# A change to a kernel

A Trainium2 kernel in Tile for eight cores. Each change is traced through the code before it is run; then its result is given, and at the end why.

## The inputs

From the reference program:

~~~python
D_MODEL = 2048
BATCH = 1
SEQ = 512
DEPTH = 1
GRID_W = 64
HEAD_DIM = 128
MIX_WIDTH = D_MODEL
NA_WIDTH = MIX_WIDTH // 2
DA_WIDTH = MIX_WIDTH - NA_WIDTH
NA_HEADS = NA_WIDTH // HEAD_DIM
DA_HEADS = DA_WIDTH // HEAD_DIM
DA_QK_DIM = HEAD_DIM // 2
NA_WIN_ROWS_MAX = 8
NA_WIN_COLS = 16
T5_BUCKETS = 32
T5_MAX_DIST = 128
D_FF = -(-8 * D_MODEL // (3 * 256)) * 256
Q_BLOCK = 128
EPS = 1e-6
PROJ_WIDTH = 3 * NA_WIDTH + 2 * DA_HEADS * 2 * DA_QK_DIM + DA_WIDTH
kernel_name = "hybrid_na_diffattn_adaln_block"
_drawn_inputs = setup_float32
def setup_float32(seed: int = 0) -> dict:
    key = jax.random.key(0)
    ks = jax.random.split(key, 20)
    f32 = jnp.float32
    D = D_MODEL
    nrm = lambda k, shape, s: jax.random.normal(k, shape, f32) * s
    return {
        "x": nrm(ks[0], (BATCH, SEQ, D), 1.0),
        "c": nrm(ks[1], (BATCH, D), 1.0),
        "w_ada": nrm(ks[2], (DEPTH, D, 6 * D), 0.5 * D ** -0.5),
        "b_ada": nrm(ks[3], (DEPTH, 6 * D), 0.01),
        "norm1_g": 1.0 + nrm(ks[4], (DEPTH, D), 0.02),
        "w_in": nrm(ks[5], (DEPTH, D, PROJ_WIDTH), D ** -0.5),
        "na_rpb": nrm(ks[6], (DEPTH, NA_HEADS, 2 * NA_WIN_ROWS_MAX - 1, 2 * NA_WIN_COLS - 1), 0.5),
        "na_out_g": 1.0 + nrm(ks[7], (DEPTH, NA_WIDTH), 0.02),
        "da_lambda": nrm(ks[8], (DEPTH, 4, DA_QK_DIM), 0.1),
        "da_subln_g": 1.0 + nrm(ks[9], (DEPTH, HEAD_DIM), 0.02),
        "t5_table": nrm(ks[10], (T5_BUCKETS, DA_HEADS), 0.5),
        "w_out": nrm(ks[11], (DEPTH, MIX_WIDTH, D), MIX_WIDTH ** -0.5),
        "norm2_g": 1.0 + nrm(ks[12], (DEPTH, D), 0.02),
        "w_gate": nrm(ks[13], (DEPTH, D, D_FF), D ** -0.5),
        "w_up": nrm(ks[14], (DEPTH, D, D_FF), D ** -0.5),
        "w_down": nrm(ks[15], (DEPTH, D_FF, D), D_FF ** -0.5),
        "final_g": 1.0 + nrm(ks[16], (D,), 0.02),
    }
def setup_float32(seed=0):
    import zlib
    import numpy as np
    out = dict(_drawn_inputs(seed))
    spreads = {}
    factors = {'b_ada': 3.978,
     'norm1_g': 8.0,
     'na_out_g': 8.0,
     'da_lambda': 5.745,
     'da_subln_g': 8.0,
     't5_table': 2.825,
     'norm2_g': 8.0,
     'final_g': 2.906}
    for name, (base, spread) in spreads.items():
        noise = np.random.default_rng([zlib.crc32(name.encode()), seed]).standard_normal(out[name].shape)
        drawn = base * np.exp(spread * noise) if base else spread * noise
        out[name] = __import__('jax').numpy.asarray(drawn.astype(out[name].dtype))
    for name, factor in factors.items():
        out[name] = (out[name] * factor).astype(out[name].dtype)
    return out
def setup_inputs():
    return {k: jnp.asarray(v).astype(jnp.bfloat16) for k, v in setup_float32(0).items()}
~~~

## The kernel

This version passes the check below. Parts that the changes do not touch are left out, as marked.

~~~python
import concourse.bass as bass
from concourse import mybir
BF = mybir.dt.bfloat16
HF = mybir.dt.float16
F32 = mybir.dt.float32
AF = mybir.ActivationFunctionType
OP = mybir.AluOpType
AX = mybir.AxisListType
EPS = 1e-6
NEG = -1.0e30
ALL = ("core_a", "core_b", "hbm")
T5_STARTS = [(-511, 15), (-90, 14), (-63, 13), (-45, 12), (-31, 11), (-22, 10), (-15, 9), (-11, 8),
             (-7, 7), (-6, 6), (-5, 5), (-4, 4), (-3, 3), (-2, 2), (-1, 1), (0, 0), (1, 17), (2, 18),
             (3, 19), (4, 20), (5, 21), (6, 22), (7, 23), (8, 24), (12, 25), (16, 26), (23, 27),
             (32, 28), (46, 29), (64, 30), (91, 31), (512, -1)]
def input_shard_spec():
    return {
        "na_rpb": (None, ALL, None, None),
        "na_out_g": (None, ALL),
        "t5_table": (None, ALL),
        "w_out": (None, None, ALL),
        "norm2_g": (None, ALL),
        "w_gate": (None, None, ALL),
        "w_up": (None, None, ALL),
        "w_down": (None, None, ALL),
        "final_g": (ALL,),
    }
def kernel(tc, ins, outs):
    nc = tc.nc
    V, S, G, T, Y = nc.vector, nc.scalar, nc.gpsimd, nc.tensor, nc.sync
# ... lines 31 to 33 left out
    def dep(a, b, sync=True):
        if not sync:
            return
        tc.add_manual_dep(a.ins, b.ins.name, mybir.DependencyInfo(
            mybir.DependencyClass.Sync if sync else mybir.DependencyClass.NoSync,
            mybir.DependencyReason.DATA), reason="order")
    queue = []
    def load(dst, src, depth=4, after=None):
        i = Y.dma_start(out=dst, in_=src)
        if len(queue) >= depth:
            dep(i, queue[-depth])
        if after is not None:
            dep(i, after)
        queue.append(i)
        return i
    PEo = tc.manual_schedule()
    with (tc.sbuf_pool(name="sb", bufs=1) as sb,
          tc.psum_pool(name="ps", bufs=1) as ps,
          tc.tile_pool(name="dr", bufs=1, space=bass.MemoryType.DRAM) as dr,
          PEo):
        NB = {"pj": 3, "sc": 2, "tr": 2, "mi": 1}
        def bank(shape, dt, name, tag="mi"):
            return ps.tile(shape, dt, name=name, tag=tag, bufs=NB[tag])
        MA = sb.tile([128, 8, 2], F32, name="MA")
        MB = sb.tile([128, 8, 2], F32, name="MB")
        M2 = sb.tile([128, 8, 4], F32, name="M2")
        ODA = sb.tile([128, 8, 512], BF, name="ODA", tag="r6", bufs=2)
        ONA = sb.tile([128, 8, 512], BF, name="ONA", tag="r6", bufs=2)
        SNA = sb.tile([128, 8, 4], F32, name="SNA")
        X2R = sb.tile([128, 2, 8, 2, 256], BF, name="X2R", tag="r7", bufs=1)
        S2R = sb.tile([128, 2, 8, 2], F32, name="S2R")
        arena = sb.tile([128, 12736], BF, name="arena", tag="r5", bufs=1)
        apos = [0]
        def at(n, dt=HF):
            o = apos[0]
            apos[0] += n
            assert apos[0] <= 12736
            return arena[:, o:o + n].bitcast(dt)
        with tc.collective(replica_groups=cores, sems=14, stream="one",
                           shared_outs=[MA[:], MB[:], M2[:], ODA[:], ONA[:], SNA[:], X2R[:], S2R[:]]) as c1:
            nhalf = sb.tile([128, 1], F32, name="nhalf")
            V.memset(nhalf[:], -0.5)
            def pw(dst, src):
                n = dst.shape[1]
                e = nhalf[:] if n == 1 else nhalf[:].to_broadcast([128, n])
                G.tensor_tensor(out=dst, in0=src, in1=e, op=OP.pow)
            def rsqrt_eps(dst, src, scale=1.0):
                V.tensor_scalar(out=dst, in0=src, scalar1=scale, scalar2=EPS, op0=OP.mult, op1=OP.add)
                pw(dst, dst)
            def gather(cc, k, dst, src, pat="R p f -> S p R f"):
                inc = cc.remote_dma_broadcast_einops(dst, src, remote_sem=cc.sems[k], repeat=pat)
                cc.wait_inc(cc.sems[k], inc, acquire=[dst])
            cg = sb.tile([32, 128], BF, name="cg")
            S.dma_start(out=cg[0:16, :], in_=ins["c"][0].rearrange("(k p) -> k p", p=128))
            S.dma_start(out=cg[16:32, :], in_=ins["norm1_g"][0].rearrange("(k p) -> k p", p=128))
            trow = sb.tile([1, 32], BF, name="trow")
            S.dma_start(out=trow[:], in_=ins["t5_table"][:, :].rearrange("a b -> b a"))
            rp = sb.tile([15, 31], BF, name="rp")
# ... lines 92 to 94 left out
            brow = sb.tile([2, 256], BF, name="brow")
            brow2 = sb.tile([4, 256], BF, name="brow2")
            ad1 = [sb.tile([128, 16, 256], BF, name=f"ad1{s}", tag="r4", bufs=2) for s in range(2)]
            winv = ins["w_in"][0].rearrange("(k p) f -> p k f", p=128)
            SEG = [3072, 4096, 5120, 0, 1024, 2048]
            wi = sb.tile([128, 16, 6, 128], BF, name="wi", tag="r1", bufs=1)
            def load_wi(k0, k1, segs):
                for s in segs:
                    load(wi[:, k0:k1, s, :], winv[:, k0:k1, bass.ds(pid * 128 + SEG[s], 128)])
            def load_ad1(s):
                for h in range(2):
                    load(ad1[s][:, 8 * h:8 * h + 8], wav[:, 8 * h:8 * h + 8, bass.ds(poff + 1024 * s, 256)])
            xa = sb.tile([128, 4, 2048], BF, name="xa", tag="r2", bufs=2)
            xn = sb.tile([128, 4, 2048], HF, name="xn", tag="r2", bufs=2)
# ... lines 109 to 119 left out
            lamt = sb.tile([128, 4, 64], BF, name="lamt")
            Y.dma_start(out=lamt[:].rearrange("p a b -> p (a b)"),
                        in_=ins["da_lambda"][:, :, :].rearrange("o a b -> o (a b)").to_broadcast([128, 256]))
            grow = sb.tile([4, 128], BF, name="grow")
# ... lines 124 to 131 left out
            xo = sb.tile([128, 4, 256], BF, name="xo", tag="xo")
            load(xo[:], xv[:, :, bass.ds(pid * 256, 256)])
            ad2 = [sb.tile([128, 16, 512], BF, name="ad2a", tag="ffa"), sb.tile([128, 16, 256], BF, name="ad2b", tag="ffb")]
            def load_ad2(t, j, s):
                for h in range(2):
                    load(t[:, 8 * h:8 * h + 8, 256 * j:256 * j + 256], wav[:, 8 * h:8 * h + 8, bass.ds(pid * 256 + 2048 * s, 256)])
# ... lines 138 to 140 left out
            onesb = sb.tile([128, 128], BF, name="onesb")
            V.memset(onesb[:], 1.0)
            ident = sb.tile([128, 128], BF, name="ident")
            G.affine_select(out=ident[:], in_=onesb[:], pattern=[[-1, 128]], compare_op=OP.is_equal, fill=0.0,
                            base=0, channel_multiplier=1)
            id16 = sb.tile([128, 128], HF, name="id16")
            V.tensor_copy(out=id16[:], in_=ident[:])
            flip = sb.tile([128, 128], BF, name="flip")
            G.affine_select(out=flip[:], in_=onesb[:], pattern=[[1, 128]], compare_op=OP.is_equal, fill=0.0,
                            base=-127, channel_multiplier=1)
            onef = sb.tile([128, 1], F32, name="onef")
            V.memset(onef[:], 1.0)
            dias = {}
            def spread_a(nm, parts, scale, n):
                sums = sb.tile([128, n], F32, name="su" + nm)
                V.tensor_reduce(out=sums[:], in_=parts, axis=AX.X, op=OP.add)
                rsqrt_eps(sums[:], sums[:], scale=scale)
                dia = sb.tile([128, n, 128], F32, name="di" + nm, tag="dia", bufs=1)
                for i in range(n):
                    V.tensor_scalar(out=dia[:, i], in0=ident[:], scalar1=sums[:, i:i + 1], scalar2=None, op0=OP.mult)
                dias[nm] = dia
            def spread_b(nm, n):
                pb_ = bank([128, n, 128], F32, "pb" + nm, "tr")
                for i in range(n):
                    T.matmul(pb_[:, i], lhsT=onef[:].to_broadcast([128, 128]), rhs=dias[nm][:, i], start=True, stop=True)
                return pb_[:].rearrange("p a b -> p (a b)")
            def colsum(dst, sq_, n):
                for i in range(n):
                    for j in range(len(sq_)):
                        T.matmul(dst[:, i:i + 1], lhsT=sq_[j][:, 128 * i:128 * i + 128], rhs=onesb[:, 0:1],
                                 start=(j == 0), stop=(j == len(sq_) - 1))
            pc = bank([128, 32], BF, "pc")
            T.transpose(pc[:], cg[:], ident[0:32, 0:32])
            ec = sb.tile([128, 16], F32, name="ec")
# ... lines 175 to 177 left out
            cs = sb.tile([128, 16], HF, name="cs")
            V.tensor_tensor(out=cs[:], in0=pc[:, 0:16], in1=ec[:], op=OP.mult)
            gn1 = sb.tile([128, 16], F32, name="gn1")
            V.tensor_copy(out=gn1[:], in_=pc[:, 16:32])
            def gemv(dst, w, c0, br, bs, bh):
                for k in range(16):
                    T.matmul(dst, lhsT=w[:, k, c0:c0 + 128], rhs=cs[:, k:k + 1], start=(k == 0), stop=False)
                T.matmul(dst, lhsT=br[:, 128 * bh:128 * bh + 128], rhs=ident[0:br.shape[0], bs:bs + 1], start=False, stop=True)
            Fr = sb.tile([1, 1024], BF, name="Fr", tag="row", bufs=1)
# ... lines 187 to 189 left out
            PB = sb.tile([15, 48], BF, name="PB")
            V.memset(PB[:], NEG)
            V.tensor_copy(out=PB[:, 15:31], in_=rp[:, 7:23])
            Fd = dr.tile([1, 1024], BF, name="Fd")
            Pd = dr.tile([15, 48], BF, name="Pd")
            EB = dr.tile([16, 15, 32], BF, name="EB")
            EA = dr.tile([2, 8, 15, 16], BF, name="EA")
# ... lines 197 to 199 left out
            BB = at(256, BF)
            BA = at(128, BF)
            pda, rda, eb, ea, fda = Pd[:], ins["na_rpb"][0, 0], EB[:], EA[:], Fd[:]
            def tables(n):
                if n == 0:
                    G.dma_start(out=Fd[:], in_=Fr[:])
                    G.dma_start(out=Pd[:], in_=PB[:])
                    for h in range(2):
                        G.dma_start(out=EA[h], in_=bass.AP(rda.tensor, rda.offset + 8 - 8 * h, [[1, 8], [31, 15], [1, 16]]))
                elif n == 1:
                    G.dma_start(out=W5, in_=bass.AP(fda.tensor, fda.offset, [[1, 128], [1, 896]]))
                    G.dma_start(out=EB[:], in_=bass.AP(pda.tensor, pda.offset, [[1, 16], [48, 15], [1, 32]]))
                    for h in range(2):
                        G.dma_start(out=tA[64 * h:64 * h + 64].rearrange("p a b -> p (a b)"),
                                    in_=bass.AP(ea.tensor, ea.offset + (1 - h) * 8 * 240, [[16, 8], [240, 8], [1, 128]]))
                else:
                    for h in range(2):
                        G.dma_start(out=tB[64 * h:64 * h + 64].rearrange("p a b -> p (a b)"),
                                    in_=bass.AP(eb.tensor, eb.offset + h * 8 * 480, [[32, 8], [480, 8], [1, 256]]))
            a1 = sb.tile([128, 16], F32, name="a1")
            def mod1(s):
                M = (MA, MB)[s]
                pm = bank([128, 2], F32, f"pm{s}")
                for h in range(2):
                    gemv(pm[:, h:h + 1], ad1[s], 128 * h, brow, s, h)
                mp = sb.tile([128, 2], F32, name=f"mp{s}")
                V.tensor_copy(out=mp[:], in_=pm[:])
                gather(c1, s, M[:], mp[:])
            def modulate(s):
                M = (MA, MB)[s]
                V.scalar_tensor_tensor(out=a1[:, 8 * s:8 * s + 8], in0=M[:, 4:8, :].rearrange("p a b -> p (a b)"), scalar=1.0,
                                       in1=gn1[:, 8 * s:8 * s + 8], op0=OP.add, op1=OP.mult)
                for k in range(8):
                    kt = 8 * s + k
                    sh = M[:, k // 2, (k % 2):(k % 2) + 1]
                    if k % 4 == 3:
                        S.activation(xT[:, kt], xT[:, kt], AF.Identity, scale=a1[:, kt:kt + 1], bias=sh)
                    else:
                        V.tensor_scalar(out=xT[:, kt], in0=xT[:, kt], scalar1=a1[:, kt:kt + 1], scalar2=sh,
                                        op0=OP.mult, op1=OP.add)
            mod1(0)
            xT = sb.tile([128, 16, 512], HF, name="xT", tag="r3", bufs=1)
            ms = sb.tile([128, 4, 2], F32, name="ms")
            rx = sb.tile([128, 4], F32, name="rx")
            CA = 1280
            def x_stat(t):
                S.activation(xn[:, t, 0:CA], xa[:, t, 0:CA], AF.Square, scale=2048.0 ** -0.5, accum_out=ms[:, t, 0:1])
                V.tensor_tensor_reduce(out=xn[:, t, CA:2048], in0=xa[:, t, CA:2048], in1=xa[:, t, CA:2048],
                                       scale=1.0 / 2048, scalar=0.0, op0=OP.mult, op1=OP.add, accum_out=ms[:, t, 1:2])
            def x_rs(t):
                V.tensor_scalar(out=rx[:, t:t + 1], in0=ms[:, t, 0:1], scalar1=ms[:, t, 1:2], scalar2=EPS, op0=OP.add, op1=OP.add)
                pw(rx[:, t:t + 1], rx[:, t:t + 1])
            def x_tr(t):
                V.tensor_scalar(out=xn[:, t], in0=xa[:, t], scalar1=rx[:, t:t + 1], scalar2=None, op0=OP.mult)
                for h in range(2):
                    pt = bank([128, 8, 128], HF, f"pt{t}{h}", (("tr", "sc"), ("tr", "sc"), ("pj", "pj"), ("pj", "mi"))[t][h])
                    for k in range(8):
                        T.transpose(pt[:, k], xn[:, t, (8 * h + k) * 128:(8 * h + k + 1) * 128], id16[:])
                    xp.append(pt)
            def x_ev(t):
                V.tensor_copy(out=xT[:, 0:8, 128 * t:128 * t + 128], in_=xp[2 * t][:])
                S.copy(out=xT[:, 8:16, 128 * t:128 * t + 128], in_=xp[2 * t + 1][:])
            xp = []
            x_stat(0)
# ... lines 264 to 276 left out
            x_ev(2)
            tables(0)
            x_ev(3)
            modulate(0)
            mod1(1)
            modulate(1)
            tables(1)
            tables(2)
            hT = xT
            wo = sb.tile([128, 16, 256], BF, name="wo", tag="r4", bufs=2)
            wov = ins["w_out"][0].rearrange("(k p) f -> p k f", p=128)
            for h in (1, 0):
                load(wo[:, 8 * h:8 * h + 8], wov[:, 8 * h:8 * h + 8])
            gu = [sb.tile([128, 5, 1408], BF, name=f"gu{q}", tag="r2", bufs=2) for q in range(2)]
            gu.append(sb.tile([128, 6, 1408], BF, name="gu2", tag="r1", bufs=1))
            wgv = ins["w_gate"][0].rearrange("(k p) f -> p k f", p=128)
            wuv = ins["w_up"][0].rearrange("(k p) f -> p k f", p=128)
            def load_gu(q, k0, n, depth):
                k = 5 * q + k0
                load(gu[q][:, k0:k0 + n, 0:704], wgv[:, k:k + n], depth)
                load(gu[q][:, k0:k0 + n, 704:1408], wuv[:, k:k + n], depth)
            for q in range(2):
                load_gu(q, 0, 2, 4)
                load_gu(q, 2, 3, 4)
            G.tensor_copy(out=BB.rearrange("p (h r c) -> p h r c", r=8, c=8), in_=tB.rearrange("p r (h c) -> p h r c", c=8))
            G.tensor_copy(out=BA.rearrange("p (h r c) -> p h r c", r=8, c=8), in_=tA.rearrange("p r (h c) -> p h r c", c=8))
            lm = sb.tile([128, 2, 64], F32, name="lm", tag="f1", bufs=3)
            lr = sb.tile([128, 2], F32, name="lr")
            V.tensor_tensor(out=lm[:], in0=lamt[:, 0:4:2], in1=lamt[:, 1:4:2], op=OP.mult)
            V.tensor_reduce(out=lr[:], in_=lm[:], axis=AX.X, op=OP.add)
            le = sb.tile([128, 2], F32, name="le")
            S.activation(le[:], lr[:], AF.Exp)
            nlam = sb.tile([128, 1], F32, name="nlam")
            V.scalar_tensor_tensor(out=nlam[:], in0=le[:, 1:2], scalar=0.2, in1=le[:, 0:1], op0=OP.subtract, op1=OP.subtract)
            pqd, pkd = bank([128, 512], F32, "pqd", "pj"), bank([128, 512], F32, "pkd", "pj")
            pvd = bank([128, 4, 128], F32, "pvd", "pj")
            first = None
            for k in range(16):
                T.matmul(pqd[:], lhsT=wi[:, k, 0], rhs=hT[:, k], start=(k == 0), stop=(k == 15))
                T.matmul(pkd[:], lhsT=wi[:, k, 1], rhs=hT[:, k], start=(k == 0), stop=(k == 15))
                for t in range(4):
                    m = T.matmul(pvd[:, t], lhsT=hT[:, k, 128 * t:128 * t + 128], rhs=wi[:, k, 2], start=(k == 0 and t == 0),
                                 stop=(k == 15), skip_group_check=True)
                    if first is None:
                        first = m
                    elif k == 0:
                        dep(m, first, False)
            qd = at(512)
            kd = at(512)
            vd = at(512).rearrange("p (a b) -> p a b", a=4)
            S.activation(qd, pqd[:], AF.Copy, scale=0.125)
            V.tensor_copy(out=kd, in_=pkd[:])
            S.copy(out=vd, in_=pvd[:])
            pg = bank([128, 4], F32, "pg")
            T.matmul(pg[:], lhsT=grow[:], rhs=ident[0:4, 0:4], start=True, stop=True)
            gcol = sb.tile([128, 4], F32, name="gcol")
            V.tensor_copy(out=gcol[:], in_=pg[:])
            g08 = sb.tile([128, 1], F32, name="g08")
            V.tensor_scalar(out=g08[:], in0=gcol[:, 3:4], scalar1=0.8, scalar2=None, op0=OP.mult)
            aT = at(2048).rearrange("p (a b) -> p a b", a=4)
            pbuf = [[at(512) for _ in range(2)] for _ in range(2)]
            dg = [at(256).rearrange("p (a b) -> p a b", a=2) for _ in range(2)]
            od = sb.tile([128, 512], BF, name="od")
            nmx = sb.tile([128, 4, 2], F32, name="nmx")
            sm = sb.tile([128, 4, 2], F32, name="sm")
            rs = sb.tile([128, 4, 2], F32, name="rs")
            def da_scores(qt):
                for m in range(2):
                    s_ = bank([128, 512], F32, f"sd{qt}{m}", "sc")
                    T.matmul(s_[:], lhsT=qd[64 * m:64 * m + 64, 128 * qt:128 * qt + 128], rhs=kd[64 * m:64 * m + 64, :],
                             start=True, stop=False)
                    T.matmul(s_[:], lhsT=flip[:], rhs=W5[:, 384 - 128 * qt:896 - 128 * qt], start=False, stop=True)
                    V.tensor_reduce(out=nmx[:, qt, m:m + 1], in_=s_[:], axis=AX.X, op=OP.max, negate=True)
                    S.activation(pbuf[m][qt % 2], s_[:], AF.Exp, bias=nmx[:, qt, m:m + 1], accum_out=sm[:, qt, m:m + 1])
            def da_diag(qt):
                V.reciprocal(out=rs[:, qt], in_=sm[:, qt])
                V.tensor_tensor(out=rs[:, qt, 1:2], in0=rs[:, qt, 1:2], in1=nlam[:], op=OP.mult)
                d = dg[qt % 2]
                for m in range(2):
                    V.tensor_scalar(out=d[:, m], in0=id16[:], scalar1=rs[:, qt, m:m + 1], scalar2=None, op0=OP.mult)
            def da_mix(qt):
                d = dg[qt % 2]
                pt = bank([128, 4, 128], F32, f"ptd{qt}", "tr")
                first = None
                for k in range(4):
                    for m in range(2):
                        a = T.matmul(pt[:, k], lhsT=pbuf[m][qt % 2][:, 128 * k:128 * k + 128], rhs=d[:, m],
                                     start=(k == 0 and m == 0), stop=(m == 1), skip_group_check=True)
                        if first is None:
                            first = a
                        elif m == 0:
                            dep(a, first, False)
                V.tensor_copy(out=aT[:, :, 128 * qt:128 * qt + 128], in_=pt[:])
            obuf = [at(128) for _ in range(2)]
            ssd = sb.tile([128, 4], F32, name="ssd")
            obs = {}
            pos = {}
            def da_out(qt):
                po = bank([128, 128], F32, f"po{qt}", "mi")
                for k in range(4):
                    T.matmul(po[:], lhsT=aT[:, k, 128 * qt:128 * qt + 128], rhs=vd[:, k], start=(k == 0), stop=(k == 3))
                S.activation(obuf[qt % 2], po[:], AF.Square, scale=128.0 ** -0.5, accum_out=ssd[:, qt:qt + 1])
                rsqrt_eps(ssd[:, qt:qt + 1], ssd[:, qt:qt + 1])
                pos[qt] = po
            def da_fin(qt):
                ob = obuf[qt % 2]
                V.tensor_scalar(out=ob, in0=pos[qt][:], scalar1=ssd[:, qt:qt + 1], scalar2=None, op0=OP.mult)
                pt = bank([128, 128], HF, f"pto{qt}", "tr")
                T.transpose(pt[:], ob, id16[:])
                V.tensor_scalar(out=od[:, 128 * qt:128 * qt + 128], in0=pt[:], scalar1=g08[:, 0:1], scalar2=None, op0=OP.mult)
            pqn, pkn = bank([128, 512], F32, "pqn", "pj"), bank([128, 512], F32, "pkn", "pj")
            pvn = bank([128, 512], F32, "pvn", "pj")
            kn_ = [0]
            def nk(n):
                for k in range(kn_[0], kn_[0] + n):
                    for p, s in ((pqn, 3), (pkn, 4), (pvn, 5)):
                        T.matmul(p[:], lhsT=wi[:, k, s], rhs=hT[:, k], start=(k == 0), stop=(k == 15))
                kn_[0] += n
            nk(1)
            da_scores(0)
            nk(3)
            for qt in range(4):
                da_diag(qt)
                da_mix(qt)
                if qt > 0:
                    da_fin(qt - 1)
                if qt == 2:
                    gather(c1, 3, ODA[:, :, 0:256], od[:, 0:256])
                if qt < 3:
                    da_scores(qt + 1)
# ... lines 407 to 411 left out
            kn = at(512)
            vn = at(512).rearrange("p (a b) -> p a b", a=4)
            vnT = at(512)
            S.activation(qn.rearrange("p (h r c) -> p h r c", h=8, r=8), pqn[:].rearrange("p (r h c) -> p h r c", r=8, h=8),
                         AF.Copy, scale=128.0 ** -0.5)
            V.tensor_copy(out=kn.rearrange("p (h r c) -> p h r c", h=8, r=8),
                          in_=pkn[:].rearrange("p (r h c) -> p h r c", r=8, h=8))
            S.copy(out=vnT.rearrange("p (h r c) -> p h r c", h=8, r=8), in_=pvn[:].rearrange("p (r h c) -> p h r c", r=8, h=8))
            da_fin(3)
            gather(c1, 4, ODA[:, :, 256:512], od[:, 256:512])
            nmn = sb.tile([128, 4], F32, name="nmn")
            smn = sb.tile([128, 4], F32, name="smn")
            rsn = sb.tile([128, 4], F32, name="rsn")
            pon = bank([128, 512], F32, "pon", "pj")
            load_gu(2, 0, 2, 3)
            load_gu(2, 2, 2, 3)
            load_gu(2, 4, 2, 3)
            gfb = sb.tile([128, 256], BF, name="gfb")
            Y.dma_start(out=gfb[:], in_=ins["final_g"][:].rearrange("(o f) -> o f", o=1).to_broadcast([128, 256]))
            wd = [sb.tile([128, 11, 256], BF, name=f"wd{q}", tag=("r4" if q < 2 else "r6"), bufs=2) for q in range(4)]
            wdv = ins["w_down"][0]
            def load_wd(q):
                for R in (2 * q, 2 * q + 1):
                    z = R % 2
                    load(wd[q][:, 5 * z:5 * z + 5], wdv[704 * R:704 * R + 640].rearrange("(i p) f -> p i f", p=128))
                    load(wd[q][64 * z:64 * z + 64, 10], wdv[704 * R + 640:704 * R + 704])
            load_wd(0)
            pnb = [at(256) for _ in range(4)]
            pTn = [at(256).rearrange("p (a b) -> p a b", a=2) for _ in range(4)]
            dgn = [at(128) for _ in range(4)]
            def na_scores(j):
                w = 128 if j == 0 else 256
                s_ = bank([128, 256], F32, f"sn{j}", ("sc", "sc", "mi", "pj")[j])
                if j == 0:
                    T.matmul(s_[0:64, 0:128], lhsT=qn[:, 0:64], rhs=kn[:, 0:128], start=True, stop=False)
                    T.matmul(s_[64:128, 0:128], lhsT=qn[:, 448:512], rhs=kn[:, 384:512], start=True, stop=False)
                    T.matmul(s_[0:64, 0:128], lhsT=flip[:, 0:64], rhs=BA, start=False, stop=True)
                    T.matmul(s_[64:128, 0:128], lhsT=flip[:, 64:128], rhs=BA, start=False, stop=True)
                else:
                    T.matmul(s_[:], lhsT=qn[:, 128 * j - 64:128 * j + 64], rhs=kn[:, 128 * j - 128:128 * j + 128],
                             start=True, stop=False)
                    T.matmul(s_[:], lhsT=flip[:], rhs=BB, start=False, stop=True)
                V.tensor_reduce(out=nmn[:, j:j + 1], in_=s_[:, 0:w], axis=AX.X, op=OP.max, negate=True)
                S.activation(pnb[j][:, 0:w], s_[:, 0:w], AF.Exp, bias=nmn[:, j:j + 1], accum_out=smn[:, j:j + 1])
            def na_diag(j):
                V.reciprocal(out=rsn[:, j:j + 1], in_=smn[:, j:j + 1])
                V.tensor_scalar(out=dgn[j], in0=id16[:], scalar1=rsn[:, j:j + 1], scalar2=None, op0=OP.mult)
            def na_mix(j):
                w = 128 if j == 0 else 256
                pt = bank([128, 2, 128], F32, f"ptn{j}", "tr")
                for b in range(w // 128):
                    T.matmul(pt[:, b], lhsT=pnb[j][:, 128 * b:128 * b + 128], rhs=dgn[j], start=True, stop=True)
                V.tensor_copy(out=pTn[j][:, 0:w // 128], in_=pt[:, 0:w // 128])
            sqn = sb.tile([128, 512], BF, name="sqn", tag="sq", bufs=2)
            def na_out(j):
                pT = pTn[j]
                if j == 0:
                    T.matmul(pon[:, 0:64], lhsT=vn[:, 0], rhs=pT[:, 0, 0:64], start=True, stop=True)
                    T.matmul(pon[:, 448:512], lhsT=vn[:, 3], rhs=pT[:, 0, 64:128], start=True, stop=True)
                    sl = [slice(0, 64), slice(448, 512)]
                else:
                    for b in range(2):
                        T.matmul(pon[:, 128 * j - 64:128 * j + 64], lhsT=vn[:, j - 1 + b], rhs=pT[:, b],
                                 start=(b == 0), stop=(b == 1))
                    sl = [slice(128 * j - 64, 128 * j + 64)]
                for z in sl:
                    S.activation(sqn[:, z], pon[:, z], AF.Square)
            pm2 = bank([128, 6], F32, "pm2", "pj")
            g1c = sb.tile([128, 2], F32, name="g1c")
            m2p = sb.tile([128, 4], F32, name="m2p")
            xTo = sb.tile([128, 2, 512], BF, name="xTo")
            def mod2(i):
                a, j, bs = ((0, 0, 2), (0, 1, 4), (1, 0, 3))[i]
                for h in range(2):
                    gemv(pm2[:, 2 * i + h:2 * i + h + 1], ad2[a], 256 * j + 128 * h, brow2, bs - 2, h)
            def mod2_done():
                V.tensor_copy(out=g1c[:], in_=pm2[:, 0:2])
                V.scalar_tensor_tensor(out=m2p[:, 0:2], in0=pm2[:, 2:4], scalar=1.0, in1=gcol[:, 0:2], op0=OP.add, op1=OP.mult)
                V.tensor_copy(out=m2p[:, 2:4], in_=pm2[:, 4:6])
            xos = {}
            def xown_pe(j):
                pt = bank([128, 4, 128], BF, f"pxo{j}", "sc")
                for t in range(4):
                    T.transpose(pt[:, t], xo[:, t, 128 * j:128 * j + 128], ident[:])
                xos[j] = pt
            def xown_ev(j):
                pt = xos[j]
                V.tensor_copy(out=xTo[:, j], in_=pt[:].rearrange("p a b -> p (a b)"))
            base = sb.tile([128, 2, 512], F32, name="base", tag="k4")
            def da_base(th, j):
                pd = bank([128, 256], F32, f"pmd{th}{j}", "pj")
                for R in range(8):
                    T.matmul(pd[:], lhsT=wo[:, 8 + R, 128 * j:128 * j + 128], rhs=ODA[:, R, 256 * th:256 * th + 256],
                             start=(R == 0), stop=(R == 7))
                V.scalar_tensor_tensor(out=base[:, j, 256 * th:256 * th + 256], in0=pd[:], scalar=g1c[:, j:j + 1],
                                       in1=xTo[:, j, 256 * th:256 * th + 256], op0=OP.mult, op1=OP.add)
            mod2(0)
            na_scores(0)
            na_scores(1)
            na_diag(0)
            na_scores(2)
            na_diag(1)
            na_scores(3)
            pvt = bank([128, 4, 128], HF, "pvt", "tr")
            for b in range(4):
                T.transpose(pvt[:, b], vnT[:, 128 * b:128 * b + 128], id16[:])
            na_mix(0)
            na_diag(2)
            S.copy(out=vn, in_=pvt[:])
            na_mix(1)
            na_diag(3)
            na_mix(2)
            na_out(0)
            na_out(1)
            na_mix(3)
            na_out(2)
            na_out(3)
            onp = sb.tile([128, 512], BF, name="onp")
            pn_nat = pon[:].rearrange("p (h r c) -> p r h c", h=8, r=8)
            on_nat = onp[:].rearrange("p (r h c) -> p r h c", r=8, h=8)
            V.tensor_scalar(out=on_nat[:, 0:4], in0=pn_nat[:, 0:4], scalar1=gcol[:, 2:3], scalar2=None, op0=OP.mult)
            S.activation(on_nat[:, 4:8], pn_nat[:, 4:8], AF.Copy, scale=gcol[:, 2:3])
            gather(c1, 5, ONA[:, :, 0:256], onp[:, 0:256])
            xown_pe(0)
            psn = bank([128, 4], F32, "psn", "tr")
            colsum(psn, [sqn[:]], 4)
            snc = sb.tile([128, 4], F32, name="snc")
            V.tensor_copy(out=snc[:], in_=psn[:])
            gather(c1, 7, SNA[:], snc[:])
            gather(c1, 6, ONA[:, :, 256:512], onp[:, 256:512])
            xown_ev(0)
            mod2(1)
            mod2(2)
            xown_pe(1)
            mod2_done()
            gather(c1, 2, M2[:], m2p[:])
            xown_ev(1)
            da_base(0, 0)
            da_base(0, 1)
            ad2c = sb.tile([128, 16, 256], BF, name="ad2c", tag="ffb")
            load_ad2(ad2c, 0, 5)
            spread_a("n", SNA[:].rearrange("p r t -> p t r"), 1.0 / 1024, 4)
            da_base(1, 0)
            da_base(1, 1)
            x2p = sb.tile([128, 2, 2, 256], BF, name="x2p")
            sqx = [sb.tile([128, 2, 256], BF, name=f"sqx{th}", tag="sq", bufs=2) for th in range(2)]
            x2ps = {}
            def na_proj(th, j):
                pd = bank([128, 256], F32, f"pmn{th}{j}", "pj")
                for R in range(8):
                    T.matmul(pd[:], lhsT=wo[:, R, 128 * j:128 * j + 128], rhs=ONA[:, R, 256 * th:256 * th + 256],
                             start=(R == 0), stop=(R == 7))
                x2ps[th, j] = pd
            def x2_make(th, j):
                t_ = sb.tile([128, 256], F32, name=f"tm{th}{j}", tag="f1", bufs=3)
                V.scalar_tensor_tensor(out=t_[:], in0=x2ps[th, j][:], scalar=g1c[:, j:j + 1],
                                       in1=rn[:, 256 * th:256 * th + 256], op0=OP.mult, op1=OP.mult)
                V.tensor_tensor(out=x2p[:, th, j], in0=t_[:], in1=base[:, j, 256 * th:256 * th + 256], op=OP.add)
                gather(c1, 8 + 2 * th + j, X2R[:, th, :, j], x2p[:, th, j])
                S.activation(sqx[th][:, j], x2p[:, th, j], AF.Square)
            def x2_sums(th):
                psx = bank([128, 2], F32, f"psx{th}", "tr")
                colsum(psx, [sqx[th][:, 0], sqx[th][:, 1]], 2)
                sxc = sb.tile([128, 2], F32, name=f"sxc{th}")
                V.tensor_copy(out=sxc[:], in_=psx[:])
                gather(c1, 12 + th, S2R[:, th], sxc[:])
            na_proj(0, 0)
            na_proj(0, 1)
            pbn = spread_b("n", 4).rearrange("p (h r c) -> p r h c", h=8, r=8)
            rn = sb.tile([128, 512], F32, name="rn")
            rn_nat = rn[:].rearrange("p (r h c) -> p r h c", r=8, h=8)
            S.copy(out=rn_nat[:, 0:4], in_=pbn[:, 0:4])
            V.tensor_copy(out=rn_nat[:, 4:8], in_=pbn[:, 4:8])
            x2_make(0, 0)
            x2_make(0, 1)
            na_proj(1, 0)
            x2_make(1, 0)
            na_proj(1, 1)
            x2_sums(0)
            x2_make(1, 1)
            pg2 = bank([128, 256], F32, "pg2")
            for k in range(8):
                T.matmul(pg2[:], lhsT=cs[:, k:k + 1].to_broadcast([128, 128]), rhs=ad2c[:, k], start=(k == 0), stop=False)
            x2_sums(1)
            for k in range(8, 16):
                T.matmul(pg2[:], lhsT=cs[:, k:k + 1].to_broadcast([128, 128]), rhs=ad2c[:, k], start=False, stop=False)
            T.matmul(pg2[:], lhsT=ident[0:4, 3:4].to_broadcast([4, 128]), rhs=brow2[:], start=False, stop=True)
            g2b = sb.tile([128, 256], F32, name="g2b")
            V.tensor_copy(out=g2b[:], in_=pg2[:])
            for q in range(1, 4):
                load_wd(q)
            sdum = sb.tile([128, 1], F32, name="sdum")
            S.activation(sdum[:], onef[:], AF.Silu)
            spread_a("x0", S2R[:, 0].rearrange("p r t -> p t r"), 1.0 / 2048, 2)
            pbx0 = spread_b("x0", 2)
            r2s = [sb.tile([128, 256], HF, name=f"r2b{th}") for th in range(2)]
            V.tensor_copy(out=r2s[0][:], in_=pbx0)
            x2t = sb.tile([128, 4, 256], BF, name="x2t", tag="xo")
            def x2_tok(t):
                pt = bank([128, 2, 128], BF, f"px{t}", "tr")
                for j in range(2):
                    T.transpose(pt[:, j], x2p[:, t // 2, j, 128 * (t % 2):128 * (t % 2) + 128], ident[:])
                V.tensor_copy(out=x2t[:, t], in_=pt[:].rearrange("p a b -> p (a b)"))
        FFa = [sb.tile([128, 4, 8, 256], BF, name="FFa0", tag="ffa")]
        FFb = [sb.tile([128, 17, 256], BF, name="FFb0", tag="ffb")]
        FF1 = sb.tile([128, 49, 256], BF, name="FF1", tag="r5", bufs=1)
        FFa.append(FF1[:, 0:32].rearrange("p (i r) f -> p i r f", i=4))
        FFb.append(FF1[:, 32:49])
        with tc.collective(replica_groups=cores, sems=12, stream="one", shared_outs=[FFa[0][:], FFb[0][:], FF1[:]]) as c2:
            h2 = sb.tile([128, 16, 512], BF, name="h2", tag="r3", bufs=1)
            KO = list(range(0, 16, 2)) + list(range(1, 16, 2))
            def make_h2(th):
                r2 = r2s[th]
                for k in KO:
                    t_ = sb.tile([128, 256], BF, name=f"ht{th}{k}", tag="ht", bufs=3)
                    V.tensor_tensor(out=t_[:], in0=X2R[:, th, k // 2, k % 2], in1=r2[:], op=OP.mult)
                    if (k // 2) % 2 == 0:
                        S.activation(h2[:, k, 256 * th:256 * th + 256], t_[:], AF.Identity,
                                     scale=M2[:, k // 2, k % 2:k % 2 + 1], bias=M2[:, k // 2, 2 + k % 2:3 + k % 2])
                    else:
                        V.tensor_scalar(out=h2[:, k, 256 * th:256 * th + 256], in0=t_[:],
                                        scalar1=M2[:, k // 2, k % 2:k % 2 + 1], scalar2=M2[:, k // 2, 2 + k % 2:3 + k % 2],
                                        op0=OP.mult, op1=OP.add)
            def mm(pt, th, i, k):
                w = gu[min(k // 5, 2)][:, k - 5 * min(k // 5, 2)]
                r = h2[:, k, 256 * th:256 * th + 256]
                if i < 5:
                    a = T.matmul(pt[:, 0], lhsT=w[:, 128 * i:128 * i + 128], rhs=r, start=(k == KO[0]), stop=(k == KO[-1]))
                    b = T.matmul(pt[:, 1], lhsT=w[:, 704 + 128 * i:832 + 128 * i], rhs=r, start=False, stop=(k == KO[-1]),
                                 skip_group_check=True)
                    if k == KO[0]:
                        dep(b, a, False)
                else:
                    T.matmul(pt[:, 0], lhsT=gu5[:, k], rhs=r,
                             start=(k == KO[0]), stop=(k == KO[-1]))
            def finish_ff(cc, k, pt, th, i):
                n = 128 if i < 5 else 64
                s_ = sb.tile([128, 256], BF, name=f"sl{th}{i}", tag="sl", bufs=2)
                S.activation(s_[0:n], pt[0:n, 0], AF.Silu)
                f_ = sb.tile([128, 256], BF, name=f"fp{th}{i}", tag="fp", bufs=2)
# ... lines 652 to 654 left out
                else:
                    u_ = sb.tile([64, 256], F32, name=f"u{th}", tag="f1", bufs=3)
# ... lines 657 to 663 left out
            gu5 = sb.tile([128, 16, 128], BF, name="gu5", tag="k4")
# ... lines 665 to 679 left out
            def rest(th, i):
                pt = bank([128, 2, 256], F32, f"gu{th}{i}", "sc" if i % 2 == 0 else "pj")
                for k in KO:
                    mm(pt, th, i, k)
                finish_ff(c2, 6 * th + i, pt, th, i)
# ... lines 685 to 690 left out
        FIN = sb.tile([128, 4, 8, 129], F32, name="FIN", tag="r7", bufs=1)
        ot = sb.tile([128, 4, 2048], BF, name="ot", tag="r3", bufs=1)
        with tc.collective(replica_groups=cores, sems=4, stream="one", shared_outs=[FIN[:]]) as c3:
            for t in range(4):
# ... lines 695 to 704 left out
                t_ = sb.tile([128, 256], F32, name=f"t1{t}", tag="f1", bufs=3)
                V.tensor_tensor(out=t_[:], in0=pd[:], in1=g2b[:], op=OP.mult)
                x3 = sb.tile([128, 256], F32, name=f"x3{t}", tag="f1", bufs=3)
                V.tensor_tensor(out=x3[:], in0=t_[:], in1=x2t[:, t], op=OP.add)
                fp = sb.tile([128, 129], F32, name=f"fin{t}", tag="fin", bufs=2)
# ... lines 710 to 712 left out
                ss = sb.tile([128, 1], F32, name=f"ss{t}")
                V.tensor_reduce(out=ss[:], in_=FIN[:, t, :, 128:129], axis=AX.XY, op=OP.add)
                rf = sb.tile([128, 1], F32, name=f"rf{t}")
# ... lines 716 to 720 left out
~~~

## The check

Each version is built for the chip and then run in the instruction-level simulator with its race detector on. The run must end, and the outputs must be finite and agree with the reference within bounds. A version can fail by a data race, a semaphore race, a deadlock, NaN or inf, wrong values, a read of memory that it has not written, or a refusal by the build. The simulator fills memory that was never written with NaN and refuses most reads of bytes that still belong to an earlier tile. Tile gives a tile its slot at its first write; tiles of one tag take their slots in the order in which the code first writes them, while other ready work may be reordered; a deadlock over slots is found when the kernel is built. The race detector takes semaphore waits and drains, with what follows from them, as order. Queue order serves between TensorE's matmuls and transposes, except in the row-tile case below; on another engine it does not order a compute instruction's write after an earlier compute instruction's read, whatever the distance. It also counts as data races, when nothing orders them, two engines on one PSUM bank and 32-partition quadrant, reads included; two matmuls from different row tiles of one tiling mode into one bank and quadrant; and two Pool instructions in which different Q7 cores both read or both write the same 16 partitions, the cores being counted from each operand's start partition. A wait on an engine's compute instruction covers its earlier compute instructions. Most reads of SBUF or PSUM bytes last written under another tensor's name are refused, padding included.

## Change 1, to the kernel above

~~~diff
--- before.py
+++ after.py
@@ -252,7 +252,7 @@
             def x_tr(t):
                 V.tensor_scalar(out=xn[:, t], in0=xa[:, t], scalar1=rx[:, t:t + 1], scalar2=None, op0=OP.mult)
                 for h in range(2):
-                    pt = bank([128, 8, 128], HF, f"pt{t}{h}", (("tr", "sc"), ("tr", "sc"), ("pj", "pj"), ("pj", "mi"))[t][h])
+                    pt = bank([128, 8, 128], HF, f"pt{t}{h}", (("tr", "sc"), ("tr", "sc"), ("pj", "pj"), ("pj", "sc"))[t][h])
                     for k in range(8):
                         T.transpose(pt[:, k], xn[:, t, (8 * h + k) * 128:(8 * h + k + 1) * 128], id16[:])
                     xp.append(pt)
@@ -277,12 +277,23 @@
             x_ev(2)
             tables(0)
             x_ev(3)
+            hT = xT
+            pqd, pkd = bank([128, 512], F32, "pqd", "pj"), bank([128, 512], F32, "pkd", "pj")
+            pvd = bank([128, 4, 128], F32, "pvd", "pj")
+            def dk(k0, k1):
+                for k in range(k0, k1):
+                    T.matmul(pqd[:], lhsT=wi[:, k, 0], rhs=hT[:, k], start=(k == 0), stop=(k == 15))
+                    T.matmul(pkd[:], lhsT=wi[:, k, 1], rhs=hT[:, k], start=(k == 0), stop=(k == 15))
+                    for t in range(4):
+                        T.matmul(pvd[:, t], lhsT=hT[:, k, 128 * t:128 * t + 128], rhs=wi[:, k, 2], start=(k == 0 and t == 0),
+                                 stop=(k == 15), skip_group_check=True)
             modulate(0)
+            dk(0, 2)
             mod1(1)
+            dk(2, 8)
             modulate(1)
             tables(1)
             tables(2)
-            hT = xT
             wo = sb.tile([128, 16, 256], BF, name="wo", tag="r4", bufs=2)
             wov = ins["w_out"][0].rearrange("(k p) f -> p k f", p=128)
             for h in (1, 0):
@@ -308,19 +319,7 @@
             S.activation(le[:], lr[:], AF.Exp)
             nlam = sb.tile([128, 1], F32, name="nlam")
             V.scalar_tensor_tensor(out=nlam[:], in0=le[:, 1:2], scalar=0.2, in1=le[:, 0:1], op0=OP.subtract, op1=OP.subtract)
-            pqd, pkd = bank([128, 512], F32, "pqd", "pj"), bank([128, 512], F32, "pkd", "pj")
-            pvd = bank([128, 4, 128], F32, "pvd", "pj")
-            first = None
-            for k in range(16):
-                T.matmul(pqd[:], lhsT=wi[:, k, 0], rhs=hT[:, k], start=(k == 0), stop=(k == 15))
-                T.matmul(pkd[:], lhsT=wi[:, k, 1], rhs=hT[:, k], start=(k == 0), stop=(k == 15))
-                for t in range(4):
-                    m = T.matmul(pvd[:, t], lhsT=hT[:, k, 128 * t:128 * t + 128], rhs=wi[:, k, 2], start=(k == 0 and t == 0),
-                                 stop=(k == 15), skip_group_check=True)
-                    if first is None:
-                        first = m
-                    elif k == 0:
-                        dep(m, first, False)
+            dk(8, 16)
             qd = at(512)
             kd = at(512)
             vd = at(512).rearrange("p (a b) -> p a b", a=4)
@@ -339,7 +338,6 @@
             od = sb.tile([128, 512], BF, name="od")
             nmx = sb.tile([128, 4, 2], F32, name="nmx")
             sm = sb.tile([128, 4, 2], F32, name="sm")
-            rs = sb.tile([128, 4, 2], F32, name="rs")
             def da_scores(qt):
                 for m in range(2):
                     s_ = bank([128, 512], F32, f"sd{qt}{m}", "sc")
@@ -349,11 +347,9 @@
                     V.tensor_reduce(out=nmx[:, qt, m:m + 1], in_=s_[:], axis=AX.X, op=OP.max, negate=True)
                     S.activation(pbuf[m][qt % 2], s_[:], AF.Exp, bias=nmx[:, qt, m:m + 1], accum_out=sm[:, qt, m:m + 1])
             def da_diag(qt):
-                V.reciprocal(out=rs[:, qt], in_=sm[:, qt])
-                V.tensor_tensor(out=rs[:, qt, 1:2], in0=rs[:, qt, 1:2], in1=nlam[:], op=OP.mult)
                 d = dg[qt % 2]
-                for m in range(2):
-                    V.tensor_scalar(out=d[:, m], in0=id16[:], scalar1=rs[:, qt, m:m + 1], scalar2=None, op0=OP.mult)
+                V.tensor_scalar(out=d[:, 0], in0=id16[:], scalar1=sm[:, qt, 0:1], scalar2=None, op0=OP.divide)
+                V.tensor_scalar(out=d[:, 1], in0=id16[:], scalar1=nlam[:], scalar2=sm[:, qt, 1:2], op0=OP.mult, op1=OP.divide)
             def da_mix(qt):
                 d = dg[qt % 2]
                 pt = bank([128, 4, 128], F32, f"ptd{qt}", "tr")
@@ -381,6 +377,8 @@
             def da_fin(qt):
                 ob = obuf[qt % 2]
                 V.tensor_scalar(out=ob, in0=pos[qt][:], scalar1=ssd[:, qt:qt + 1], scalar2=None, op0=OP.mult)
+            def da_tr(qt):
+                ob = obuf[qt % 2]
                 pt = bank([128, 128], HF, f"pto{qt}", "tr")
                 T.transpose(pt[:], ob, id16[:])
                 V.tensor_scalar(out=od[:, 128 * qt:128 * qt + 128], in0=pt[:], scalar1=g08[:, 0:1], scalar2=None, op0=OP.mult)
@@ -396,10 +394,12 @@
             da_scores(0)
             nk(3)
             for qt in range(4):
+                if qt > 0:
+                    da_fin(qt - 1)
                 da_diag(qt)
                 da_mix(qt)
                 if qt > 0:
-                    da_fin(qt - 1)
+                    da_tr(qt - 1)
                 if qt == 2:
                     gather(c1, 3, ODA[:, :, 0:256], od[:, 0:256])
                 if qt < 3:
@@ -417,17 +417,11 @@
             V.tensor_copy(out=kn.rearrange("p (h r c) -> p h r c", h=8, r=8),
                           in_=pkn[:].rearrange("p (r h c) -> p h r c", r=8, h=8))
             S.copy(out=vnT.rearrange("p (h r c) -> p h r c", h=8, r=8), in_=pvn[:].rearrange("p (r h c) -> p h r c", r=8, h=8))
-            da_fin(3)
-            gather(c1, 4, ODA[:, :, 256:512], od[:, 256:512])
             nmn = sb.tile([128, 4], F32, name="nmn")
             smn = sb.tile([128, 4], F32, name="smn")
-            rsn = sb.tile([128, 4], F32, name="rsn")
             pon = bank([128, 512], F32, "pon", "pj")
             load_gu(2, 0, 2, 3)
             load_gu(2, 2, 2, 3)
-            load_gu(2, 4, 2, 3)
-            gfb = sb.tile([128, 256], BF, name="gfb")
-            Y.dma_start(out=gfb[:], in_=ins["final_g"][:].rearrange("(o f) -> o f", o=1).to_broadcast([128, 256]))
             wd = [sb.tile([128, 11, 256], BF, name=f"wd{q}", tag=("r4" if q < 2 else "r6"), bufs=2) for q in range(4)]
             wdv = ins["w_down"][0]
             def load_wd(q):
@@ -435,7 +429,6 @@
                     z = R % 2
                     load(wd[q][:, 5 * z:5 * z + 5], wdv[704 * R:704 * R + 640].rearrange("(i p) f -> p i f", p=128))
                     load(wd[q][64 * z:64 * z + 64, 10], wdv[704 * R + 640:704 * R + 704])
-            load_wd(0)
             pnb = [at(256) for _ in range(4)]
             pTn = [at(256).rearrange("p (a b) -> p a b", a=2) for _ in range(4)]
             dgn = [at(128) for _ in range(4)]
@@ -454,8 +447,7 @@
                 V.tensor_reduce(out=nmn[:, j:j + 1], in_=s_[:, 0:w], axis=AX.X, op=OP.max, negate=True)
                 S.activation(pnb[j][:, 0:w], s_[:, 0:w], AF.Exp, bias=nmn[:, j:j + 1], accum_out=smn[:, j:j + 1])
             def na_diag(j):
-                V.reciprocal(out=rsn[:, j:j + 1], in_=smn[:, j:j + 1])
-                V.tensor_scalar(out=dgn[j], in0=id16[:], scalar1=rsn[:, j:j + 1], scalar2=None, op0=OP.mult)
+                V.tensor_scalar(out=dgn[j], in0=id16[:], scalar1=smn[:, j:j + 1], scalar2=None, op0=OP.divide)
             def na_mix(j):
                 w = 128 if j == 0 else 256
                 pt = bank([128, 2, 128], F32, f"ptn{j}", "tr")
@@ -485,7 +477,6 @@
                 for h in range(2):
                     gemv(pm2[:, 2 * i + h:2 * i + h + 1], ad2[a], 256 * j + 128 * h, brow2, bs - 2, h)
             def mod2_done():
-                V.tensor_copy(out=g1c[:], in_=pm2[:, 0:2])
                 V.scalar_tensor_tensor(out=m2p[:, 0:2], in0=pm2[:, 2:4], scalar=1.0, in1=gcol[:, 0:2], op0=OP.add, op1=OP.mult)
                 V.tensor_copy(out=m2p[:, 2:4], in_=pm2[:, 4:6])
             xos = {}
@@ -505,7 +496,6 @@
                              start=(R == 0), stop=(R == 7))
                 V.scalar_tensor_tensor(out=base[:, j, 256 * th:256 * th + 256], in0=pd[:], scalar=g1c[:, j:j + 1],
                                        in1=xTo[:, j, 256 * th:256 * th + 256], op0=OP.mult, op1=OP.add)
-            mod2(0)
             na_scores(0)
             na_scores(1)
             na_diag(0)
@@ -515,15 +505,20 @@
             pvt = bank([128, 4, 128], HF, "pvt", "tr")
             for b in range(4):
                 T.transpose(pvt[:, b], vnT[:, 128 * b:128 * b + 128], id16[:])
+            S.copy(out=vn, in_=pvt[:])
+            da_fin(3)
             na_mix(0)
             na_diag(2)
-            S.copy(out=vn, in_=pvt[:])
+            da_tr(3)
+            gather(c1, 4, ODA[:, :, 256:512], od[:, 256:512])
             na_mix(1)
             na_diag(3)
+            xown_pe(0)
             na_mix(2)
             na_out(0)
             na_out(1)
             na_mix(3)
+            xown_pe(1)
             na_out(2)
             na_out(3)
             onp = sb.tile([128, 512], BF, name="onp")
@@ -532,27 +527,29 @@
             V.tensor_scalar(out=on_nat[:, 0:4], in0=pn_nat[:, 0:4], scalar1=gcol[:, 2:3], scalar2=None, op0=OP.mult)
             S.activation(on_nat[:, 4:8], pn_nat[:, 4:8], AF.Copy, scale=gcol[:, 2:3])
             gather(c1, 5, ONA[:, :, 0:256], onp[:, 0:256])
-            xown_pe(0)
+            mod2(0)
             psn = bank([128, 4], F32, "psn", "tr")
             colsum(psn, [sqn[:]], 4)
             snc = sb.tile([128, 4], F32, name="snc")
             V.tensor_copy(out=snc[:], in_=psn[:])
             gather(c1, 7, SNA[:], snc[:])
             gather(c1, 6, ONA[:, :, 256:512], onp[:, 256:512])
+            V.tensor_copy(out=g1c[:], in_=pm2[:, 0:2])
             xown_ev(0)
-            mod2(1)
-            mod2(2)
-            xown_pe(1)
-            mod2_done()
-            gather(c1, 2, M2[:], m2p[:])
             xown_ev(1)
             da_base(0, 0)
             da_base(0, 1)
+            mod2(1)
+            mod2(2)
+            mod2_done()
+            gather(c1, 2, M2[:], m2p[:])
             ad2c = sb.tile([128, 16, 256], BF, name="ad2c", tag="ffb")
             load_ad2(ad2c, 0, 5)
+            load_gu(2, 4, 2, 3)
+            gfb = sb.tile([128, 256], BF, name="gfb")
+            Y.dma_start(out=gfb[:], in_=ins["final_g"][:].rearrange("(o f) -> o f", o=1).to_broadcast([128, 256]))
+            load_wd(0)
             spread_a("n", SNA[:].rearrange("p r t -> p t r"), 1.0 / 1024, 4)
-            da_base(1, 0)
-            da_base(1, 1)
             x2p = sb.tile([128, 2, 2, 256], BF, name="x2p")
             sqx = [sb.tile([128, 2, 256], BF, name=f"sqx{th}", tag="sq", bufs=2) for th in range(2)]
             x2ps = {}
@@ -577,6 +574,7 @@
                 gather(c1, 12 + th, S2R[:, th], sxc[:])
             na_proj(0, 0)
             na_proj(0, 1)
+            da_base(1, 0)
             pbn = spread_b("n", 4).rearrange("p (h r c) -> p r h c", h=8, r=8)
             rn = sb.tile([128, 512], F32, name="rn")
             rn_nat = rn[:].rearrange("p (r h c) -> p r h c", r=8, h=8)
@@ -584,10 +582,11 @@
             V.tensor_copy(out=rn_nat[:, 4:8], in_=pbn[:, 4:8])
             x2_make(0, 0)
             x2_make(0, 1)
+            da_base(1, 1)
             na_proj(1, 0)
+            x2_sums(0)
             x2_make(1, 0)
             na_proj(1, 1)
-            x2_sums(0)
             x2_make(1, 1)
             pg2 = bank([128, 256], F32, "pg2")
             for k in range(8):
~~~

### Trace

1. Hunks in the diff's order.
 - `pt31` moves from tag `mi` to `sc`.
 - `pqd`, `pkd`, `pvd` (tag `pj`) move up; their k loop becomes `dk(0,2)`, `dk(2,8)`, `dk(8,16)` around `mod1(1)` and `modulate(1)`.
 - `rs` is dropped; `da_diag` divides by `sm`.
 - `da_fin` splits into `da_fin` (V scaling of `pos[qt]`) and `da_tr` (tag `tr`); in the loop `da_fin(qt-1)` goes ahead of `da_diag`.
 - `da_fin(3)` and gather 4 leave the place before the NA part. `load_gu(2,4,2,3)`, `gfb` and `load_wd(0)` move down. `rsn` is dropped.
 - `g1c`'s copy leaves `mod2_done`; `mod2(0)` moves after gather 5; `da_fin(3)`, `da_tr(3)` and gather 4 go in after `pvt`; `xown_pe` moves earlier.
 - `mod2(1)`, `mod2(2)` and gather 2 follow `da_base(0,*)`; `da_base(1,*)` goes among the projections; `x2_sums(0)` moves ahead of `x2_make(1,0)`.

2. Does `pt31` in `sc` get a slot? The `sc` order is `pt01`, `pt11`, `pt31`, `sd00`. Two slots, so `pt31` needs `pt01` free, read by `S.copy` in `x_ev(0)`. Thirteen lines are left out before `x_ev(2)`; they would hold the remaining stat, rs and tr calls and `x_ev(0)`, `x_ev(1)`, but their order is not printed. No cycle shows in the printed lines. `pt31` is then freed by `x_ev(3)`, ahead of `sd00`.

3. Are the `dk` reads ordered? `pqd`, `pkd`, `pvd` take the slots of `pt20`, `pt21`, `pt30`, freed by `x_ev(2)` and `x_ev(3)`, both above. `dk(0,2)` reads `hT[:, 0:2]`, written by `modulate(0)`; `dk(2,8)` reads up to 7, also `modulate(0)`'s; `dk(8,16)` follows `modulate(1)`, which writes 8 to 15 only. All are Tile-tracked tiles.

4. Does the split break accumulation? Each of the three groups has its own bank. `pvd` has `start` only at k=0, t=0; other t find cleared bits and overwrite, then accumulate, as the Trainium skill's PSUM page states for groups in one bank. `mod1(1)` writes `pm1` in the `mi` bank, so its `first_mm` clears nothing there. The removed `dep(m, first, False)` returned at `if not sync: return`, so no wait is lost.

5. Are the divisions legal and equal? `d[:,0] = id16 / sm0`; `d[:,1] = id16 * nlam / sm1`. Both pointer scalars are F32 [128,1] operands, sharing a dtype as the vector page asks. `sm` comes from `accum_out` of an Exp whose row maximum gives 1, so it is at least about 1, and off-diagonal zeros stay zero. `smn` likewise. No reader of `rs` or `rsn` is left.

6. The loop, by hand. qt=0: diag, mix, scores(1). qt=1: `da_fin(0)` reads `po0` and writes `obuf[0]`; then `da_tr(0)` transposes it. qt=2 sends gather 3 after `da_tr(1)`, so `od[:, 0:256]` is complete. qt=3 finishes column 2. `da_out(qt)` lies in the left-out lines; `pos[3]` must exist by the later `da_fin(3)`, so `po3` is written before the NA part or at least before that call.

7. Tag `mi` has one slot. Its writers, in order: `pm0`, `pm1`, `pg`, `po0`..`po3`, then `sn2`, since `na_scores(2)` picks the third of `("sc", "sc", "mi", "pj")`, then `pg2`. What frees `po3` for `sn2`? Its readers are the Square in `da_out(3)` and `V.tensor_scalar(out=ob, in0=pos[qt][:], ...)` in `da_fin(3)`. Before the change `da_fin(3)` stood ahead of every `na_scores`. Now the text runs `na_scores(0)`, `na_scores(1)`, `na_diag(0)`, `na_scores(2)`, `na_diag(1)`, `na_scores(3)`, `pvt`, `S.copy(out=vn...)`, `da_fin(3)`.

8. Follow it in written order. PE's first `sn2` matmul waits for `po3`'s release. That release waits for `da_fin(3)` on V. In V's written order the `tensor_reduce` of `sn2` into `nmn[:, 2:3]` stands before `da_fin(3)`, and it waits for the `sn2` matmul. That is a cycle: PE on V, V on PE. No other slot exists: `NB["mi"]` is 1.

9. Can V take `da_fin(3)` early? Its operands, `po3` and `ssd[:, 3:4]`, do not depend on `sn2`, so a scheduler free to pick ready work would pass. But the body is inside `PEo = tc.manual_schedule()`, whose name says that the written order is kept. The no-op `dep(..., False)` calls fit this: the earlier code got its order without them. In the earlier version, each single-slot `mi` handover that is printed has its last reader written before the next writer, so none of these needed reordering. Whether the manual order binds V as well as PE is not printed; this is the point of doubt.

10. Tag `pj` afterwards. Order `pqn, pkn, pvn`, `sn3`, `pon`, `pm2`, `pmd00`, `pmd01`. `sn3` takes a slot freed by the evacuations. `pmd00` and `pmd01` take `sn3`'s and `pon`'s, whose readers (the `tensor_reduce`, the Exp, Squares and `on_nat` writes) are written before. `pm2` stays live through `mod2_done`. `pmn00`, `pmn01`, `pmd10` need those three, all released above; `pmd11`, `pmn10`, `pmn11` follow `pmd10`'s and `x2_make(0,*)`'s reads. No cycle.

11. `g1c` is copied from `pm2[:, 0:2]` after `mod2(0)` and before `da_base(0,0)`. `mod2(1)` then writes other columns; its first matmul clears bits, not data, and Tile serialises the bank between V and PE.

12. Tags `tr` and `sc`: `pvt`, `ptn0`, `pto3`, `ptn1`. `pvt` is freed by the S copy written before `pto3`; `ptn0` by `na_mix(0)`'s copy. `pxo0` and `pxo1` take `sn0`'s and `sn1`'s banks after their Exps. Both close.

13. Loads: `ad2c` waits for `ad2b`'s last use in `mod2(2)`; the later `gu2`, `gfb` and `wd0` loads queue behind it, and nothing on PE before `mod2(2)` reads them. `wd0` uses `ad1[1]`'s freed `r4` slot. Gathers keep one semaphore each; the issue order on every core is identical, with only 12 moving ahead of 10. No fault.

14. Weighing. Arithmetic, accumulation, reads and gathers close. One fault remains: `po3` holds the only `mi` bank while `sn2` is written, and its release is written after `sn2`'s reader on the same engine. With the manual schedule holding written order, the build should report a slot deadlock before any run. Should V be reordered, the version would pass, the riskiest access then being `sn2`'s write after `da_fin(3)`. The forecast is a deadlock.

Verdict before the run: it deadlocks (chance of passing: 36 in 100).

### Result

The version deadlocked.

~~~text
concourse.bass_interp.DeadlockException: Deadlock detected!
Tile sn2_812 (needed by I-813, InstMatmult from kernel.py::444) is waiting for a slot of tag 'mi' of pool 'ps' (bufs=1); all of that tag's slots are held by po3_765.
Tile ad2c_1020 (needed by I-1021, InstDMACopy from kernel.py::42) is waiting for a slot of tag 'ffb' of pool 'sb' (bufs=1); all of that tag's slots are held by ad2b_181.
If the tiles on a line above must be live at the same time, raise bufs= for their tag or give some of them another tag.
Core 0, ins I-814, InstMatmult from kernel.py::446 deadlocked waiting for instruction I-813, InstMatmult from kernel.py::444 to start in instruction I-814
Core 0, ins I-815, InstTensorReduce from kernel.py::447 deadlocked waiting for instruction I-814, InstMatmult from kernel.py::446 to complete in instruction I-815
Core 0, ins I-816, InstActivation from kernel.py::448 deadlocked waiting for instruction I-815, InstTensorReduce from kernel.py::447 to complete in instruction I-816
Core 0, ins I-817, InstTensorScalarPtr from kernel.py::450 deadlocked waiting for instruction I-815, InstTensorReduce from kernel.py::447 to start in instruction I-817
Core 0, ins I-819, InstMatmult from kernel.py::444 deadlocked waiting for instruction I-814, InstMatmult from kernel.py::446 to start in instruction I-819
Core 0, ins I-820, InstMatmult from kernel.py::446 deadlocked waiting for instruction I-819, InstMatmult from kernel.py::444 to start in instruction I-820
Core 0, ins I-821, InstTensorReduce from kernel.py::447 deadlocked waiting for instruction I-820, InstMatmult from kernel.py::446 to complete in instruction I-821
Core 0, ins I-821, InstTensorReduce from kernel.py::447 deadlocked waiting for instruction I-817, InstTensorScalarPtr from kernel.py::450 to start in instruction I-821
Core 0, ins I-822, InstActivation from kernel.py::448 deadlocked waiting for instruction I-821, InstTensorReduce from kernel.py::447 to complete in instruction I-822
[cut]
~~~

## Trying a fix

Steps 7 and 8 found this fault: sn2_812 is the mi tile that I-813 (line 444) must write, po3_765 holds the one slot, and I-815 (line 447) is the reduction written ahead of da_fin(3). A repair can put po3's last reader before na_scores(2); the ad2c_1020 line is downstream, since mod2(2) releases ad2b_181 later.

~~~diff
--- before.py
+++ after.py
@@ -500,4 +500,5 @@
             na_scores(1)
             na_diag(0)
+            da_fin(3)
             na_scores(2)
             na_diag(1)
@@ -507,5 +508,4 @@
                 T.transpose(pvt[:, b], vnT[:, 128 * b:128 * b + 128], id16[:])
             S.copy(out=vn, in_=pvt[:])
-            da_fin(3)
             na_mix(0)
             na_diag(2)
~~~

With da_fin(3) before na_scores(2), po3 is released before any instruction that waits for sn2. It writes obuf[1], whose earlier reader da_tr(1) is already written, and da_tr(3) keeps its new place. Counted by hand, pj, tr and sc hand over in written order, and ad2c follows mod2(2). The remaining risk is a later race, or a wrong value among the moved gathers and divisions, that this deadlock hid. Chance of passing: 82 in 100.

The patched version stopped with an error in the simulator.

~~~text
concourse.bass_interp.WorkerFailure: Worker process crashed during simulation: 1 (exit code 1), 2 (exit code 1), 3 (exit code 1), 4 (exit code 1), 5 (exit code 1), 6 (exit code 1), 7 (exit code 1), 8 (exit code 1)
Worker 1 raised NotImplementedError: DVE TensorScalarPtr wait:S[Activation_88]>=17 out=[dt.float16@arena_114_set+7296:[[12736, 128], [1, 128]]] in=[dt.float16@id16_192_set:[[128, 128], [1, 128]], dt.float32@sm_592_set:[[8, 128], [1, 1]]] op0=AluOpType.divide reverse0=False op1=AluOpType.bypass reverse1=False apply_transpose=False is_tensor_scalar_addr=False is_scalar_tensor_tensor=False is_tensor_tensor_scan=False negate_second_output=False  update:S[DVE_88]++1 layer=timed_kernel: divide has no VectorE implementation on trn2 (neuron-cc rejects it); use GpSimd
(The other workers' errors are in this exception's `raised`, and on stderr.)
~~~

### A second try, on top of the first

The first cause was right: the mi deadlock is gone and a fault it hid now shows. The message names a TensorScalarPtr on the Vector engine with op0 divide, id16 and the first column of sm as inputs and a float16 output in the arena. That is the line of da_diag(0) that the change wrote for d[:, 0] in place of V.reciprocal and a product. Step 5 asked whether the divisions were legal, but checked operands and values only. The next line has divide as op1, and na_diag has it as op0, so both carry the same slip. A repair can supply reciprocals through V.reciprocal and multiply by them. Taking them in place in sm and smn, each sum having no other printed reader, keeps rs and rsn dropped and keeps the fused product with nlam; nothing new is put on Pool between the gathers.

~~~diff
--- before.py
+++ after.py
@@ -349,6 +349,7 @@
             def da_diag(qt):
                 d = dg[qt % 2]
-                V.tensor_scalar(out=d[:, 0], in0=id16[:], scalar1=sm[:, qt, 0:1], scalar2=None, op0=OP.divide)
-                V.tensor_scalar(out=d[:, 1], in0=id16[:], scalar1=nlam[:], scalar2=sm[:, qt, 1:2], op0=OP.mult, op1=OP.divide)
+                V.reciprocal(out=sm[:, qt], in_=sm[:, qt])
+                V.tensor_scalar(out=d[:, 0], in0=id16[:], scalar1=sm[:, qt, 0:1], scalar2=None, op0=OP.mult)
+                V.tensor_scalar(out=d[:, 1], in0=id16[:], scalar1=nlam[:], scalar2=sm[:, qt, 1:2], op0=OP.mult, op1=OP.mult)
             def da_mix(qt):
                 d = dg[qt % 2]
@@ -448,5 +449,6 @@
                 S.activation(pnb[j][:, 0:w], s_[:, 0:w], AF.Exp, bias=nmn[:, j:j + 1], accum_out=smn[:, j:j + 1])
             def na_diag(j):
-                V.tensor_scalar(out=dgn[j], in0=id16[:], scalar1=smn[:, j:j + 1], scalar2=None, op0=OP.divide)
+                V.reciprocal(out=smn[:, j:j + 1], in_=smn[:, j:j + 1])
+                V.tensor_scalar(out=dgn[j], in0=id16[:], scalar1=smn[:, j:j + 1], scalar2=None, op0=OP.mult)
             def na_mix(j):
                 w = 128 if j == 0 else 256
~~~

No printed divide is left, and the three diagonals get the values of the passing version up to rounding. Each column of sm and smn is written once by an Exp, then inverted once and read, with Tile ordering the engines. No tile or space is added. The in-place write is the small new risk; the larger one is a race or a wrong value in the moved matmuls and gathers. Chance of passing: 84 in 100.

The patched version passed the check.

The run confirms that the two patches together pass; the patched version was not run on a chip. The patch cures both faults for the check. It gives up the late place of `da_fin(3)`, behind `S.copy(out=vn, in_=pvt[:])`, and the divisions. `rs` and `rsn` stay dropped and the product with `nlam` stays fused. No printed `divide` is left to mend. The `na_diag` hunk had no run of its own and is not proven needed alone.

## Why change 1 failed

The slot rule decides the first fault: a PSUM tag with one bank hands it on only after the last reader of the tile that holds it, and under this schedule V keeps its written order. The bank count comes from `NB`, the order from the message, where V instructions wait for earlier ones to start. Before the change, `da_fin(3)` stood ahead of every `na_scores` and protected the handover.

The second fault stood behind it: VectorE on trn2 has no implementation of `divide`, as the simulator's message says, whatever the operands and their values. Before the change, `V.reciprocal` followed by `OP.mult` protected `da_diag` and `na_diag`. The deadlock stopped the first version before any division was executed.

On a chip. The build stops while the instructions are being ordered, so no program exists and nothing reaches a chip.

The trace in hindsight. The forecast of a deadlock was right; steps 7 and 8 decided it.

Step 5 asks whether the divisions are legal and checks dtypes, values and readers, but not whether the engine has the operation. The run of the first patch shows that it does not. Step 14 is therefore wrong that arithmetic closes, that one fault remains, and that the version would pass with V reordered.

Step 7 lists "Its writers, in order: `pm0`, `pm1`, `pg`" and leaves out `pc`, which takes the default tag `mi` and comes first; the cycle does not depend on it.

Step 9's doubt, whether the written order binds V as well as PE, is settled by the message. That step guessed from the name `manual_schedule`.

Steps 2 and 6 rested partly on left-out lines, where the calls of `x_ev(0)` and `da_out` stand. The patched version keeps the moved matmuls and gathers as the change placed them, so its pass bears out what the trace said of their order.

To carry over. When a reader of a tile in a tag whose slots are all held is moved later under a manual schedule, check that it is still written, on its engine, ahead of every instruction that depends on the tile that takes over that slot. When an operation is swapped for another, check also that its engine implements the new one.
